# A change to a kernel

A Trainium2 kernel in raw Bass. Each change is traced through the code before it is run; then its result is given, and at the end why.

## The inputs

From the reference program:

~~~python
D_MODEL = 1024
BATCH = 1
SEQ = 256
DEPTH = 2
EPS = 1e-6
A_GROUPS = 4
A_GROUP_DIM = 128
A_CHUNK = 128
A_WIDTH = A_GROUPS * A_GROUP_DIM
B_WINDOWS = (2, 4, 8, 16)
B_GROUPS = 4
B_GROUP_DIM = 128
B_WIDTH = B_GROUPS * B_GROUP_DIM
C_HEADS = 8
C_HEAD = 64
C_WIDTH = C_HEADS * C_HEAD
C_DECAY_LORA = 64
C_AAA_LORA = 64
C_GATE_LORA = 128
C_LORA = C_DECAY_LORA + C_AAA_LORA + C_GATE_LORA
C_PROJ = 3 * C_WIDTH + C_LORA
C_GN_EPS = 64e-5
D_HEADS = 8
D_HEAD = 64
D_WIDTH = D_HEADS * D_HEAD
D_GROUPS = 2
D_STATE = 128
D_CONV = 4
D_CHUNK = 128
D_CONV_DIM = D_WIDTH + 2 * D_GROUPS * D_STATE
N_BRANCH = 4
BRANCH_WIDTH = 512
IN_SPLITS = (2 * A_WIDTH, B_WIDTH, C_PROJ, D_WIDTH, D_CONV_DIM, D_HEADS, N_BRANCH * D_MODEL)
IN_DIM = sum(IN_SPLITS)
D_FF = 3584
N_EXPERTS = 8
TOP_K = 2
N_DENSE = (DEPTH + 1) // 2
N_MOE = DEPTH // 2
kernel_name = 'hybrid_gated_4mixer_moe_trunk'
F32 = jnp.float32
~~~

The reference program's inputs, by name, type and shape:

~~~text
x: float32 [1, 256, 1024]
norm_mix_g: float32 [2, 1024]
w_in: float32 [2, 1024, 8968]
a_ln_g: float32 [2, 512]
a_ln_b: float32 [2, 512]
a_w_s: float32 [2, 4, 128, 128]
a_b_s: float32 [2, 4, 128]
b_w_pool: float32 [2, 4, 128, 128]
b_scale: float32 [2, 512]
c_mix: float32 [2, 1792]
c_w0: float32 [2, 512]
c_w2: float32 [2, 64, 512]
c_a0: float32 [2, 512]
c_a2: float32 [2, 64, 512]
c_g2: float32 [2, 128, 512]
c_k_k: float32 [2, 512]
c_k_a: float32 [2, 512]
c_r_k: float32 [2, 8, 64]
c_ln_g: float32 [2, 512]
c_ln_b: float32 [2, 512]
d_conv_w: float32 [2, 4, 1024]
d_conv_b: float32 [2, 1024]
d_dt_bias: float32 [2, 8]
d_a_log: float32 [2, 8]
d_skip: float32 [2, 8]
d_norm_g: float32 [2, 512]
w_branch: float32 [2, 4, 512, 1024]
w_out: float32 [2, 1024, 1024]
norm_ffn_g: float32 [2, 1024]
ffn_w_gate: float32 [1, 1024, 3584]
ffn_w_up: float32 [1, 1024, 3584]
ffn_w_down: float32 [1, 3584, 1024]
moe_router: float32 [1, 1024, 8]
moe_w_gate: float32 [1, 8, 1024, 3584]
moe_w_up: float32 [1, 8, 1024, 3584]
moe_w_down: float32 [1, 8, 3584, 1024]
norm_final_g: float32 [1024]
~~~

## The kernel

This version passes the check below. Parts that the changes do not touch are left out, as marked.

~~~python
from contextlib import ExitStack
import concourse.bass as bass
from concourse import mybir
F32 = mybir.dt.float32
F32R = mybir.dt.float32r
ALU = mybir.AluOpType
ACT = mybir.ActivationFunctionType
AX_X = mybir.AxisListType.X
P = 128
T = 256
D = 1024
DT = D // P
L = 2
NCH = T // P
# ... lines 15 to 17 left out
H = 8
# ... lines 19 to 28 left out
FLOOR = 1e-24
# ... lines 30 to 33 left out
N_SLOTS = 5
HALF = 1024
MERGE_ORDER = [0, 1, 3, 2]
# ... lines 37 to 49 stand in the diff
N_GU = FT
N_DOWN = DT * FT // BLK
# ... lines 52 to 69 left out
CC, _n = {}, 0
for _name, _k in CC_LIST:
    CC[_name] = _n
    _n += _k
NCC = _n
# ... lines 75 to 81 left out
NSW = _n
NREP = 3 * 512
# ... lines 84 to 93 stand in the diff
    for _v in range(LEVELS):
        _b = _r0 + 6 * _v
        if _v:
            M_USES += [(f"z0{_v - 1}{_c}", (_b - 2) % 4), (f"z1{_v - 1}{_c}", (_b - 1) % 4)]
        M_USES += [(f"t0{_v}{_c}", _b % 4), (f"t1{_v}{_c}", (_b + 1) % 4)]
        _n = "x" if _v < LEVELS - 1 else "z"
        M_USES += [(f"{_n}0{_v}{_c}", (_b + 2) % 4), (f"{_n}1{_v}{_c}", (_b + 3) % 4)]
# ... lines 101 to 107 stand in the diff
    G_USES += [(("gate", _s, 0), 0), (("gate", _s, 1), 1), (("pj", _s, 0), 2), (("pj", _s, 1), 3)]
G_USES += [(("gate", 6, 0), 0), (("gate", 6, 1), 1), (("gate", 7, 0), 2), (("gate", 7, 1), 3),
# ... lines 110 to 113 left out
    for stage, bank in uses:
        total[bank] += 1
        assert stage not in plan
# ... lines 117 to 119 left out
SIDE_AT, _n = {}, 0
for _name, _k in SIDE:
    SIDE_AT[_name] = (_n, _n + _k)
    _n += _k
SIDE_END = _n
G_PLAN, G_TOTAL = bank_plan(G_USES)
def trunk(nc, x_in, stream, pp_in, cc_in, sw_in, rep_in, out):
    with ExitStack() as ctx:
        def sb(name, shape):
            return ctx.enter_context(nc.sbuf_tensor(name, shape, F32))
        def sem(name):
            return ctx.enter_context(nc.semaphore(name))
        x = sb("x", [P, DT, T])
        h_at = -(-nc.sbuf_base // 32) * 32
        h = sb("h", [P, DT, T])
        h_high = ctx.enter_context(nc.sbuf_tensor("h_high", [P, DT, T], F32R))
        ring_at = -(-nc.sbuf_base // 32) * 32
# ... lines 137 to 142 stand in the diff
        rstd = sb("rstd", [P, T])
        rms = sb("rms", [P, T])
        small = sb("small", [P, 256])
        arena_at = -(-nc.sbuf_base // 32) * 32
        arena = sb("arena", [P, 31336])
        def part(name, at, shape):
# ... lines 149 to 154 left out
        def tiles(at, n, w=T):
            return area(at, n * w).rearrange("p (n t) -> p n t", n=n)
# ... lines 157 to 162 left out
        def along(ap, w):
            return ap.unsqueeze(2).to_broadcast([ap.shape[0], ap.shape[1], w])
        ident, ones, heads = const("ident"), const("ones"), const("heads")
# ... lines 166 to 195 left out
        nb = tiles(15976, 4)
        ka = tiles(17000, 4)
# ... lines 198 to 205 left out
        tt = tiles(9744, H, P)
        bv = tiles(10792, 4)
        gg = tiles(11816, 4)
        oo = tiles(6144, 4)
        dif = tiles(20072, CT)
        w_log, c_sum, aa, kk = (tiles(20072 + i * 1024, 4) for i in range(4))
# ... lines 212 to 217 stand in the diff
        mg = [tiles(12840, 2), tiles(13352, 2), h[:, 4:6, :], h[:, 6:8, :]]
        mg_low = [part("mg_low0", 12840, [2, T]), part("mg_low1", 13352, [2, T])]
        mg_low += [nc.alloc_sbuf_tensor_at(f"mg_low{i}", [P, 2, T], F32R, offset=h_at + 4 * 512 * i) for i in (2, 3)]
        mg_high = part("mg_high", 15976, [DT, T])
        def sg_of(step, i):
            return area(4096 + 512 * i, 512) if step == STEPS - 1 else sg[:, i, :]
# ... lines 224 to 268 left out
        v_seq = sem("v_seq")
# ... lines 270 to 272 left out
        S = {n: sem(n) for n in (
            "conv_done conv_silu dt_raw dt_exp cs_ready seg_ready seg_exp "
            "mt_ready d_endraw d_endexp xde_ready er_ready csc_ready yd_ready ydsq "
            "v_stats v_std vn_ready wm_ready ya_ready pooled zc_mixed lora_ready "
# ... lines 277 to 283 stand in the diff
            eng.wait_ge(m_filled[bank], l * M_TOTAL[bank] + n)
        def m_free(eng, l, stage):
            bank, n = M_PLAN[stage]
            if l * M_TOTAL[bank] + n > 1:
                eng.wait_ge(m_drained[bank], l * M_TOTAL[bank] + n - 1)
        def m_done(eng, l, stage):
            bank, n = M_PLAN[stage]
            eng.wait_ge(m_drained[bank], l * M_TOTAL[bank] + n)
# ... lines 292 to 298 left out
        def mb(stage):
            return mbank[M_PLAN[stage][0]]
# ... lines 301 to 334 left out
            def add(self, ins, s):
                ins.then_inc(s, 1)
                self.n[id(s)] = self.n.get(id(s), 0) + 1
            def step(self, ins, s=None):
                s = s or self.own
                self.add(ins, s)
                self.eng.wait_ge(s, self.n[id(s)])
        block = ctx.enter_context(nc.Block())
        @block.sync
        def _(sp):
            first = CC["ident"]
            sp.dma_start(x[:, :, :], x_in).then_inc(x_loaded, 16)
            sp.dma_start(cc[:, 0:first], cc_in[:, 0:first]).then_inc(consts_in, 16)
            sp.dma_start(pp[:, :, :], pp_in).then_inc(consts_in, 16)
            for s in range(RING):
                sp.dma_start(ring[:, s, :], stream[s]).then_inc(landed[s], 16)
                if s == 1:
                    sp.dma_start(sw[:, :], sw_in[0]).then_inc(layer_in, 16)
                    sp.dma_start(cc[:, first:N_KEPT], cc_in[:, first:N_KEPT]).then_inc(all_consts_in, 16)
                    counts = cc_in[:, CC["count"]:CC["count"] + 4 * T].rearrange("p (g t) -> p g t", g=4)
                    sp.dma_start(early[:, :, :], counts[:, :, 0:EARLY]).then_inc(all_consts_in, 16)
                    sp.dma_start(rep[:, :], rep_in[0]).then_inc(layer_in, 16)
# ... lines 357 to 373 left out
        def _(pe):
            pe.wait_ge(consts_in, 32)
            def mm(o, a, b, start=True, stop=True):
                return pe.matmul(o, a, b, start=start, stop=stop, skip_group_check=True)
# ... lines 378 to 384 left out
            def fill(l, stage, last):
                last.then_inc(m_filled[M_PLAN[stage][0]], 1)
            def feature_sum(l, stage, mat, src, n, scale=1):
                m_free(pe, l, stage)
                for j in range(n):
                    last = mm(mb(stage)[:, 0:T], mat, src[:, j, :], j == 0, j == n - 1)
                fill(l, stage, last)
            def two_banks(l, name, lhs, rhs):
                for i in range(2):
                    m_free(pe, l, f"{name}{i}")
# ... lines 395 to 400 stand in the diff
                    last = pe.transpose(mb(stage)[:, i * P:(i + 1) * P], src, ident)
                fill(l, stage, last)
            def project(l, lo, hi):
                for n in range(lo, hi):
# ... lines 405 to 423 left out
                    else:
                        g_free(pe, l, (name, i))
                        for j in range(2):
                            for k in range(DT):
                                if n == 0 and j == 0 and k % 2 == 0:
                                    pe.wait_ge(S["h_split"], 8 * l + k // 2 + 1)
# ... lines 430 to 515 left out
            def mixer_c(l):
                def side(point):
                    merge_quarters(l, *SIDE_AT[point])
# ... lines 519 to 522 left out
                two_banks(l, "cw", lambda j: w2[:, j * P:(j + 1) * P], lambda j: zc[0:64, 12, 1:T + 1])
                two_banks(l, "ca", lambda j: a2[:, j * P:(j + 1) * P], lambda j: zc[64:P, 12, 1:T + 1])
# ... lines 525 to 536 stand in the diff
                turn(l, "nt", [nb[:, j, 0:P] for j in range(4)])
                for c in range(NCH):
# ... lines 539 to 624 left out
                    if c == 0:
# ... lines 626 to 628 left out
                        for hd in range(H):
                            o = mb("S")[half(hd), (hd // 2) * 64:(hd // 2 + 1) * 64]
                            mm(o, kbt[:, 0, hd * 64:(hd + 1) * 64], cv[:, 0, hd * 64:(hd + 1) * 64], True, False)
                            last = mm(o, kbt[:, 1, hd * 64:(hd + 1) * 64], ub[:, hd * 64:(hd + 1) * 64], False, True)
                        fill(l, "S", last)
                side("mu")
                m_done(pe, l, "O1")
# ... lines 636 to 642 stand in the diff
                return half_slot(l, m, b), half_ring(ring_low, l, m, b)
            def merge_quarters(l, lo, hi):
                for n in range(lo, hi):
                    (step, unit), part = MERGE_CHUNKS[n // 4], n % 4
                    half, quarter = part // 2, part % 2
# ... lines 648 to 654 left out
                    else:
                        branch = MERGE_ORDER[step // 2]
                        if part == 0:
                            pe.wait_ge(S["y_low_ready"], 2 * (4 * l + step // 2 + 1))
# ... lines 659 to 665 left out
            def merge(l):
                merge_quarters(l, SIDE_END, 12 * STEPS)
                for i, b in ((0, 0), (1, 0), (0, 1), (1, 1), (2, 0), (2, 1), (3, 0), (3, 1)):
# ... lines 669 to 671 left out
                    for j in range(2):
                        for k in range(4):
                            kt = 4 * b + k
                            if i == 0 and j == 0 and k % 2 == 0:
                                pe.wait_ge(S["mg_low_ready"], 4 * l + kt // 2 + 1)
# ... lines 677 to 686 left out
            def ffn_split():
                low = [ring_low[:, i, :].rearrange("p (b m) -> p b m", b=BLK) for i in range(RING)]
                high = [w_high[:, i, :].rearrange("p (b m) -> p b m", b=BLK) for i in range(2)]
                for s in range(FT):
# ... lines 691 to 693 left out
                    for j in range(2):
                        for k in range(DT):
                            if s == 0 and j == 0 and k % 2 == 0:
                                pe.wait_ge(S["h_split"], 4 + k // 2 + 1)
# ... lines 698 to 750 left out
            def experts():
# ... lines 752 to 754 left out
                with pe.Fori(0, E) as e:
                    groups = e * GROUPS
                    for n in range(N_FFN):
# ... lines 758 to 765 left out
                        for k in range(4):
                            if n < N_GU:
                                bank = gbank[2 * (n // 4 % 2) + n % 4 // 2]
                                kt = 4 * (n % 2) + k
                                last = three(bank[0:CAP, :], hg_high[:, kt, :], hg_low[:, kt, :], wh[:, k, :], wl[:, k, :],
                                             kt == 0, kt == DT - 1)
                            else:
                                kt = 2 * (n - N_GU) + k // 2
# ... lines 774 to 872 left out
        def _(act):
# ... lines 874 to 877 left out
            gn_eps = cc[:, CC["gn_eps"]:CC["gn_eps"] + 1]
            def drain(l, stage, ins):
                q.add(ins, m_drained[M_PLAN[stage][0]])
# ... lines 881 to 887 left out
            def evacuate(l, units):
                for unit in units:
                    name, i = unit
                    act.wait_ge(chunks_used, unit_chunk(l, unit) + 1)
                    src = gb(unit)[:, :]
# ... lines 893 to 912 left out
            def mixer_d(l):
# ... lines 914 to 918 left out
                drain(l, "bt", A(btok[:, :, :], mb("bt")[:, 0:T].rearrange("p (g n) -> p g n", g=2), ACT.Copy))
# ... lines 920 to 928 left out
                drain(l, "st", A(st[:, :, :], mb("st")[:, :].rearrange("p (g n) -> p g n", g=2), ACT.Copy))
# ... lines 930 to 936 left out
                drain(l, "dn", A(rms[:, :], mb("dn")[:, 0:T], ACT.Sqrt, scale=1.0 / 512, bias=eps))
# ... lines 938 to 940 left out
            def mixer_b(l):
                for i in range(2):
                    filled(act, l, f"b{i}")
                    for j in range(2):
                        ins = A(yB[:, 2 * i + j, :], mb(f"b{i}")[:, j * T:(j + 1) * T], ACT.Copy, scale=par(l, "b_scale", 2 * i + j))
                        (q.add(ins, a_seq) if j == 0 else drain(l, f"b{i}", ins))
            def mixer_c(l):
                def side(first, last=None):
                    gates(l, SIDE_AT[first][0], SIDE_AT[last or first][1])
# ... lines 950 to 957 left out
                for name, dst, bias in (("cw", w_log, "w0"), ("ca", aa, "a0")):
                    for i in range(2):
                        filled(act, l, f"{name}{i}")
                        for j in range(2):
                            ins = A(dst[:, 2 * i + j, :], mb(f"{name}{i}")[:, j * T:(j + 1) * T], ACT.Sigmoid,
                                    bias=par(l, bias, 2 * i + j))
                            (q.add(ins, a_seq) if j == 0 else drain(l, f"{name}{i}", ins))
                for i in range(2):
# ... lines 966 to 988 stand in the diff
                        if v:
                            side(f"t{v}{c}")
                        for g in range(2):
                            st_ = f"z{g}{v - 1}{c}" if v else f"zi{g}{c}"
                            filled(act, l, st_)
                            drain(l, st_, A(zz[:, 4 * g:4 * g + 4, :], mb(st_)[:, :].rearrange("p (i t) -> p i t", i=4), ACT.Copy))
# ... lines 995 to 997 left out
                    if c == 0:
                        act.wait_ge(S["ab_ready"], l + 1)
                    else:
                        filled(act, l, "S")
                    for i in range(2):
                        drain(l, f"W{i}{c}", A(wb[:, i * T:(i + 1) * T], mb(f"W{i}{c}")[:, 0:T], ACT.Copy))
                    side(f"U{c}")
                    filled(act, l, f"U{c}")
                    drain(l, f"U{c}", A(ub, mb(f"U{c}")[:, :], ACT.Copy))
                    side(f"O{c}")
                    filled(act, l, f"O{c}")
                    drain(l, f"O{c}", A(oo[:, :, c * P:(c + 1) * P], mb(f"O{c}")[:, :].rearrange("p (j t) -> p j t", j=4), ACT.Copy))
                side("mu")
# ... lines 1011 to 1020 stand in the diff
                    m, b = n // 2, n % 2
                    c = chunk0(l) + NZ + m
                    act.wait_ge(landed[c % RING], 16 * (c // RING + 1))
                    half_free(act, l, m, b)
                    A(half_slot(l, m, b), half_ring(ring, l, m, b), ACT.Copy).then_inc(z_high_ready, 1)
                    highs[0] += 1
            highs = [0]
            def y_split(l, branch):
                for i in range(2):
# ... lines 1030 to 1032 left out
                    A(y_high[:, two, :], (yA, yB, yC, yD)[branch][:, two, :], ACT.Copy).then_inc(S["y_high_ready"], 1)
            def gates(l, lo, hi):
# ... lines 1035 to 1041 stand in the diff
                    n = 2 * step + i
                    unit = ("gate", step, i)
                    act.wait_ge(chunks_used, unit_chunk(l, unit) + 1)
                    if step < STEPS - 1 and 2 * STEPS * l + n > 1:
                        act.wait_ge(merged, 2 * STEPS * l + n - 1)
# ... lines 1047 to 1061 left out
            def split_h(n):
                for i in range(4):
                    act.wait_ge(h_ready, DT * n + 2 * i + 2)
                    A(h_high[:, 2 * i:2 * i + 2, :], h[:, 2 * i:2 * i + 2, :], ACT.Copy).then_inc(S["h_split_high"], 1)
# ... lines 1066 to 1079 left out
            def gathered():
                for i in range(2):
                    A(hg_high[:, 4 * i:4 * i + 4, :], mbank[i][:, 0:4 * CAP].rearrange("p (j s) -> p j s", j=4), ACT.Copy)\
                        .then_inc(S["hg_high_ready"], 1)
            def output():
                for i in range(2):
                    A(ytok[:, i * 512:(i + 1) * 512], mbank[2 + i][0:CAP, :], ACT.Copy).then_inc(S["y_ready"], 1)
            def experts():
                act.wait_ge(S["hg_filled"], 2)
                gathered()
                with act.Fori(0, E) as e:
                    groups = e * GROUPS
                    for n in range(N_FFN):
# ... lines 1093 to 1096 left out
                        if n == 2:
                            act.wait_ge(chunks_used, e * N_FFN + MOE0)
                            act.wait_ge(S["back_filled"], e * 4)
                            act.wait_ge(S["zeroed"], 2)
                            output()
                        if n % 4 == 0 and 4 <= n <= N_GU:
                            g = n // 4 - 1
                            act.wait_ge(chunks_used, e * N_FFN + (MOE0 + n - 2))
                            A(sil_tok[:, g % 2, :], gbank[2 * (g % 2)][0:CAP, :], ACT.Silu).then_inc(S["silu_tok"], 1)
                        if n >= 9 and (n - 9) % 4 == 0 and n <= 33:
                            g = (n - 9) // 4
                            act.wait_ge(S["hid_turned"], groups + (g + 1))
                            A(eu_high[:, 4 * g:4 * g + 4, :], mbank[g % 2][:, 0:4 * CAP].rearrange("p (j s) -> p j s", j=4), ACT.Copy)\
                                .then_inc(S["eu_high_ready"], 1)
                        if n == 39:
                            act.wait_ge(S["hg_filled"], e * 2 + 4)
                            gathered()
                act.wait_ge(chunks_used, N_CHUNKS)
                act.wait_ge(S["back_filled"], 4 * E)
# ... lines 1116 to 1121 left out
            for l in range(L):
                if l == 0:
                    act.wait_ge(x_loaded, 16)
                norm(lambda i: act.wait_ge(ffn_drained, FT + i + 1) if l else None, lambda: filled(act, l, "norm1"),
                     lambda ins: drain(l, "norm1", ins), lambda: (z_high(l, 0), z_high(l, 1)))
# ... lines 1127 to 1132 left out
                    evacuate(l, Z_UNITS[n:n + 1])
                mixer_d_dt(l)
# ... lines 1135 to 1140 stand in the diff
                    m_done(act, l, "S")
# ... lines 1142 to 1149 stand in the diff
                if l == 0:
                    act.dma_start(rep[:, :], rep_in[1]).then_inc(layer_in, 16)
                    act.wait_ge(chunks_used, unit_chunk(l, ("pj", 7, 0)) + 1)
                    high(0)
                norm(lambda i: act.wait_ge(x_mixed, N_OUT * l + i + 1), lambda: filled(act, l, "norm2"), lambda ins: drain(l, "norm2", ins),
# ... lines 1155 to 1177 left out
        def _(pool):
# ... lines 1179 to 1181 left out
            for l in range(L):
# ... lines 1183 to 1202 left out
                for n in range(4, 12):
                    pool.wait_ge(S["gated"], 8 * l + n - 3)
                    pool.wait_ge(merged, 2 * STEPS * l + n)
                    G.tensor_tensor(mg[n % 4], sg_of(n // 2, n % 2).rearrange("p (j t) -> p j t", j=2), mg[n % 4], ALU.add).then_inc(merged, 1)
        @block.vector
        def _(dve):
# ... lines 1209 to 1211 left out
            def marker():
                return V.tensor_copy(small[:, 60:61], small[:, 61:62])
            q.step(V.memset(small[:, 60:62], 0.0))
            dve.wait_ge(consts_in, 32)
            def drain(stage, ins):
                q.add(ins, m_drained[M_PLAN[stage][0]])
# ... lines 1218 to 1235 left out
            def mixer_d_conv(l):
                for i in range(4):
                    g_done(dve, l, ("xbc", i))
                for k in range(4):
                    z_low(l, 8 + k)
                    for j in range(8):
# ... lines 1242 to 1244 left out
                        else:
                            ins = V.scalar_tensor_tensor(conv[:, j, :], xbc[:, j, k:k + T], w, conv[:, j, :], ALU.mult, ALU.add)
# ... lines 1247 to 1252 left out
            def mixer_d(l):
# ... lines 1254 to 1297 left out
                for c in range(NCH):
                    filled(dve, l, f"yd{c}")
                    for j in range(4):
                        ins = V.scalar_tensor_tensor(yD[:, j, c * P:(c + 1) * P], conv[:, j, c * P:(c + 1) * P], par(l, "skip", j),
                                                     mb(f"yd{c}")[:, j * P:(j + 1) * P], ALU.mult, ALU.add)
                        (q.add(ins, v_seq) if j < 3 else drain(f"yd{c}", ins))
                m_done(dve, l, "yd1")
                m_done(dve, l, "yd0")
                dve.wait_ge(v_seq, q.n[id(v_seq)])
# ... lines 1307 to 1312 left out
                for j in range(4):
                    ins = V.scalar_tensor_tensor(yD[:, j, :], yD[:, j, :], par(l, "norm_d", j), rstd[:, :], ALU.mult, ALU.mult)
# ... lines 1315 to 1332 left out
            def mixer_a_out(l):
                for i in range(2):
                    g_done(dve, l, ("u", i))
                for c in range(NCH):
                    filled(dve, l, f"a{c}")
                    y = yA[:, :, c * P:(c + 1) * P]
                    drain(f"a{c}", TT(y, mb(f"a{c}")[:, :].rearrange("p (g t) -> p g t", g=4),
                                      rep[:, 1024:1536].rearrange("p (g t) -> p g t", g=4), ALU.add))
                    m_done(dve, l, f"a{c}")
                    q.step(TT(y, y, u[:, :, c * P:(c + 1) * P], ALU.mult), S["ya_ready"])
# ... lines 1343 to 1350 stand in the diff
                now = zc[:, :, 1:T + 1]
                q.step(TT(dif[:, :, :], zc[:, :, 0:T], now, ALU.subtract))
                for j in range(CT):
                    ins = V.scalar_tensor_tensor(zc[:, j, 1:T + 1], dif[:, j, :], par(l, "mix", j), zc[:, j, 1:T + 1], ALU.mult, ALU.add)
                    (q.add(ins, v_seq) if j < CT - 1 else q.step(ins, S["zc_mixed"]))
                dve.wait_ge(v_seq, q.n[id(v_seq)])
# ... lines 1357 to 1360 left out
                dve.wait_ge(v_seq, q.n[id(v_seq)])
# ... lines 1362 to 1366 left out
                dve.wait_ge(S["reset_ready"], l + 1)
                flat = lambda ap: ap.rearrange("p j t -> p (j t)")
                q.step(V.tensor_tensor_scan(flat(c_sum), reset, flat(w_log), 0.0, ALU.mult, ALU.add))
                by_chunk = lambda ap: flat(ap).rearrange("p (n t) -> p n t", t=P)
# ... lines 1371 to 1376 left out
                m_done(dve, l, "ca0")
                m_done(dve, l, "ca1")
                for j in range(4):
                    q.add(V.tensor_scalar(k2[:, j, :], aa[:, j, :], -1.0, par(l, "k_a", j), ALU.add, ALU.mult), v_seq)
                dve.wait_ge(v_seq, q.n[id(v_seq)])
# ... lines 1382 to 1395 stand in the diff
                    if j < 3:
                        q.add(ins, v_seq)
# ... lines 1398 to 1416 stand in the diff
                    filled(dve, l, f"bo{i}")
# ... lines 1418 to 1424 stand in the diff
                        four = slice(4 * g, 4 * g + 4)
                        filled(dve, l, f"n{g}{c}")
                        if c and g == 0:
                            filled(dve, l, "O0")
                        drain(f"n{g}{c}", TT(xx[:, four, :], mb(f"n{g}{c}")[:, :].rearrange("p (i t) -> p i t", i=4), over(const("low2"), 4), ALU.mult))
# ... lines 1430 to 1432 left out
                    for slot in S_ORDER:
                        st_ = f"s{slot}{c}"
                        filled(dve, l, st_)
                        drain(st_, TT(sc[:, slot, :, :].rearrange("p (b a) t -> p b (a t)", b=2), mb(st_)[:, :].rearrange("p (b f) -> p b f", b=2), over(mask, 2), ALU.mult))
# ... lines 1437 to 1439 left out
                    for lv in range(LEVELS):
                        off = cc[:, CC["off"] + lv * P:CC["off"] + (lv + 1) * P]
                        for g in range(2):
                            four = slice(4 * g, 4 * g + 4)
                            filled(dve, l, f"t{g}{lv}{c}")
                            src = mb(f"t{g}{lv}{c}")[:, :].rearrange("p (i t) -> p i t", i=4)
                            drain(f"t{g}{lv}{c}", TT(tt[:, four, :], src, over(off, 4), ALU.mult))
# ... lines 1447 to 1449 left out
                        for g in range(2):
# ... lines 1451 to 1457 left out
                            drain(st_, TT(to[:, four, :], mb(st_)[:, :].rearrange("p (i t) -> p i t", i=4), to[:, four, :], ALU.add))
# ... lines 1459 to 1461 left out
                    if c == 0:
                        filled(dve, l, "S")
                        drain("S", TT(s0[:, :, :], mb("S")[:, 0:256].rearrange("p (j f) -> p j f", j=4), along(small[:, 28:32], 64), ALU.mult))
# ... lines 1465 to 1469 left out
                for i in range(2):
                    filled(dve, l, f"mu{i}")
                filled(dve, l, "mu1")
                for i in range(2):
                    o2 = oo[:, 2 * i:2 * i + 2, :].rearrange("p j t -> p (j t)")
# ... lines 1475 to 1488 stand in the diff
                for i in range(2):
                    m_done(dve, l, f"bo{i}")
                    m_done(dve, l, f"cg{i}")
                z_lows(l, 44)
                q.step(TT(oo[:, :, :], oo[:, :, :], bv[:, :, :], ALU.add))
                for i in range(2):
# ... lines 1495 to 1501 stand in the diff
                    m, b = n // 2, n % 2
                    lows[0] += 1
                    dve.wait_ge(z_high_ready, lows[0])
                    TT(half_ring(ring_low, l, m, b), half_ring(ring, l, m, b), half_slot(l, m, b), ALU.subtract).then_inc(z_low_ready, 1)
            lows = [0]
            def y_lows(l, branch):
                for i in range(2):
                    dve.wait_ge(S["y_high_ready"], 2 * (4 * l + MERGE_ORDER.index(branch)) + i + 1)
                    two = slice(2 * i, 2 * i + 2)
                    TT(y_low[branch][:, two, :], (yA, yB, yC, yD)[branch][:, two, :], y_high[:, two, :], ALU.subtract).then_inc(S["y_low_ready"], 1)
            def products(l, lo, hi):
                for n in range(2 * STEPS):
# ... lines 1514 to 1519 stand in the diff
                            q.add(TT(mg[n], gb(unit)[:, :].rearrange("p (j t) -> p j t", j=2), sg_of(step, i).rearrange("p (j t) -> p j t", j=2),
                                     ALU.mult), g_drained[G_PLAN[unit][0]])
# ... lines 1522 to 1529 stand in the diff
                            dve.wait_ge(merged, 2 * STEPS * l + n)
                            q.add(TT(mg[n % 4], sg_of(step, i).rearrange("p (j t) -> p j t", j=2), mg[n % 4], ALU.add), merged)
                            if i == 1:
                                for p in (n % 4 - 1, n % 4):
# ... lines 1534 to 1540 stand in the diff
                    dve.wait_ge(chunks_used, unit_chunk(l, unit) + 1)
                    x2 = x[:, 2 * i:2 * i + 2, :]
                    q.add(TT(x2, gb(unit)[:, :].rearrange("p (j t) -> p j t", j=2), x2, ALU.add), g_drained[G_PLAN[unit][0]])
                    g_done(dve, l, unit)
                    q.add(marker(), x_mixed)
# ... lines 1546 to 1549 left out
            def split_h(n):
                for i in range(4):
                    dve.wait_ge(S["h_split_high"], 4 * n + i + 1)
                    two = slice(2 * i, 2 * i + 2)
                    TT(h_low[i // 2][:, 2 * (i % 2):2 * (i % 2) + 2, :], h[:, two, :], h_high[:, two, :], ALU.subtract).then_inc(S["h_split"], 1)
# ... lines 1555 to 1558 left out
            def dense():
                for n in range(FT):
# ... lines 1561 to 1564 left out
                    TT(gu_tmp, gbank[n % 4][:, T:2 * T], sil[:, n % 7, :], ALU.mult).then_inc(S["gu_part"], 1)
                    dve.wait_ge(S["gu_part"], n * 2 + 1)
                    V.tensor_copy(gu_high[:, n, :], gu_tmp).then_inc(S["gu_part"], 1)
                    dve.wait_ge(S["gu_part"], n * 2 + 2)
# ... lines 1569 to 1607 left out
            def experts():
# ... lines 1609 to 1613 left out
                with dve.Fori(0, E) as e:
                    groups = e * GROUPS
                    for n in range(N_FFN):
# ... lines 1617 to 1627 left out
                        if n >= 6 and (n - 6) % 4 == 0 and n <= 30:
# ... lines 1629 to 1632 left out
                            TT(hid_tok[:, g % 2, :], gbank[2 * (g % 2) + 1][0:CAP, :], sil_tok[:, g % 2, :], ALU.mult)\
                                .then_inc(S["hid_ready"], 1)
                        if n >= 10 and (n - 10) % 4 == 0 and n <= 34:
                            g = (n - 10) // 4
                            dve.wait_ge(S["eu_high_ready"], groups + (g + 1))
                            TT(eu_low[:, 4 * g:4 * g + 4, :], mbank[g % 2][:, 0:4 * CAP].rearrange("p (j s) -> p j s", j=4),
                               eu_high[:, 4 * g:4 * g + 4, :], ALU.subtract).then_inc(S["eu_ready"], 1)
                        if n == 40:
                            dve.wait_ge(S["hg_high_ready"], e * 2 + 4)
# ... lines 1642 to 1687 left out
            for l in range(L):
                z_low(l, 0)
                norm(lambda: m_done(dve, l, "norm1"), lambda k: par(l, "norm_mix", k), h_ready)
                dve.wait_ge(h_ready, 2 * DT * l + DT)
                split_h(2 * l)
# ... lines 1693 to 1698 stand in the diff
                mixer_a(l)
                mixer_d(l)
# ... lines 1701 to 1710 left out
                else:
# ... lines 1712 to 1714 left out
                    dve.wait_ge(S["back_drained"], 4 * E + 4)
# ... lines 1716 to 1729 left out
def kernel(x, norm_mix_g, w_in, a_ln_g, a_ln_b, a_w_s, a_b_s, b_w_pool, b_scale, c_mix, c_w0, c_w2, c_a0, c_a2, c_g2,
# ... lines 1731 to 1777 left out
    rep = np.zeros((L, P, NREP), np.float32)
# ... lines 1779 to 1799 left out
    cc = np.zeros((P, NCC), np.float32)
# ... lines 1801 to 1814 left out
~~~

## The check

Each version is built for the chip and then run in the instruction-level simulator with its race detector on. The run must end, and the outputs must be finite and agree with the reference within bounds. A version can fail by a data race, a semaphore race, a deadlock, NaN or inf, wrong values, a read of memory that it has not written, or a refusal by the build. The simulator fills memory that was never written with NaN and refuses most reads of bytes that still belong to an earlier tile.

## Change 1, to the kernel above

~~~diff
--- before.py
+++ after.py
@@ -37,13 +37,13 @@
 STEPS = 8
 N_MERGE = 3 * STEPS
 MERGE_CHUNKS = [(_s, _u) for _s in range(STEPS - 2) for _u in range(3)] + [(6, 0), (6, 1), (7, 0), (7, 1), (6, 2), (7, 2)]
-SIDE = [("cw", 8), ("ss", 4), ("bo", 8), ("kt", 8)]
+SIDE = [("cw", 8), ("ss", 4), ("bo", 8), ("sr", 4), ("kt", 4)]
 for _c in range(2):
     SIDE += [(f"s1{_c}", 1), (f"s2{_c}", 1), (f"s3{_c}", 1)]
     for _v in range(6):
         SIDE += [(f"t{_v}{_c}", 1), (f"z{_v}{_c}", 1 + (_v > 1))]
     SIDE += [(f"U{_c}", 1), (f"O{_c}", 1)]
-SIDE += [("mu", 4), ("va", 4)]
+SIDE += [("mu", 4), ("va", 4), ("vr", 4)]
 N_OUT = DT // 2
 N_LATE = N_MERGE + N_OUT
 N_MIX = NZ + N_LATE
@@ -84,10 +84,10 @@
 M_USES = ([("norm1", 0), ("dt", 1), ("cb", 2), ("xt0", 3), ("xt1", 0), ("bt", 1), ("dtT", 2)]
           + [(f"row{i}", (3 + i) % 4) for i in range(4)]
           + [("st", 3), ("yd0", 0), ("yd1", 1), ("a0", 2), ("a1", 3), ("dn", 0), ("b0", 1), ("b1", 2)]
-          + [("cw0", 3), ("cw1", 0), ("ca0", 1), ("ca1", 2), ("cg0", 3), ("cg1", 0), ("ss0", 1), ("ss1", 2),
-             ("bo0", 3), ("bo1", 0), ("vt0", 1), ("vt1", 2), ("kt", 3), ("nt", 0)])
+          + [("cw0", 3), ("cw1", 0), ("ca0", 1), ("ca1", 2), ("cg0", 3), ("cg1", 0), ("ss", 1),
+             ("bo0", 2), ("bo1", 3), ("vt0", 0), ("vt1", 1), ("sr0", 2), ("sr1", 3), ("kt", 0), ("nt", 1)])
 for _c in range(NCH):
-    _r = 2 * _c
+    _r = 2 * _c + 1
     _r0 = _r + 1
     M_USES += [(f"n0{_c}", (_r + 1) % 4), (f"n1{_c}", (_r + 2) % 4)] + [(f"s{_h}{_c}", (_r + 3 + _i) % 4) for _i, _h in enumerate(S_ORDER)]
     M_USES += [(f"zi0{_c}", (_r + 3) % 4), (f"zi1{_c}", _r % 4)]
@@ -101,7 +101,7 @@
     M_USES += [(f"W0{_c}", (_r0 + 2) % 4), (f"W1{_c}", (_r0 + 3) % 4), (f"U{_c}", _r0 % 4), (f"O{_c}", (_r0 + 1) % 4)]
     if _c == 0:
         M_USES += [("S", (_r0 + 2) % 4)]
-M_USES += [("mu0", 1), ("mu1", 2), ("va0", 3), ("va1", 0)]
+M_USES += [("mu0", 2), ("mu1", 3), ("va", 0), ("vr0", 1), ("vr1", 2)]
 M_USES += [("norm2", 0)]
 G_USES = [((u, i), n % 4) for n, (u, i) in enumerate(Z_UNITS)]
 for _s in range(STEPS - 2):
@@ -137,6 +137,7 @@
         ring = sb("ring", [P, RING, CW])
         cc = sb("cc", [P, N_KEPT])
         early = sb("early", [P, 4, EARLY])
+        by_head = sb("by_head", [P, 4, H])
         pp = sb("pp", [P, L, NPP])
         sw = sb("sw", [P, NSW])
         rep = sb("rep", [P, NREP])
@@ -212,6 +213,7 @@
         e_in, e_neg, e_ex = (tiles(7696 + i * 1024, 4) for i in range(3))
         k2 = tiles(10792, 4)
         reset = area(8720, 1024)
+        spread = rep[0:H, 1024:1536]
         tmp1 = tiles(18024, 4)
         tmp2 = tiles(19048, 4)
         sg = rep[:, 0:1024].rearrange("p (b f) -> p b f", b=2)
@@ -277,7 +279,7 @@
             "cum_ready e_ready kr_ready krsq ss_ready ss_sqrt rk_ready ab_ready x_ready "
             "s0_ready cent osq yc_ready gated b_done logits_top probs comb_ready crow_ready "
             "out_ready ffn_x combs_done places rows_done tok_done htok_done flag_ready put_ready back_ready "
-            "reset_ready y_high_ready y_low_ready mg_high_ready mg_low_ready hg_filled hg_high_ready hg_ready silu_tok hid_ready hid_turned eu_high_ready eu_ready y_ready zeroed back_filled back_drained h_split h_split_high gu_part").split()}
+            "by_head_ready spread_ready sr_ready vr_ready reset_ready y_high_ready y_low_ready mg_high_ready mg_low_ready hg_filled hg_high_ready hg_ready silu_tok hid_ready hid_turned eu_high_ready eu_ready y_ready zeroed back_filled back_drained h_split h_split_high gu_part").split()}
         flag = ctx.enter_context(nc.sbuf_tensor("flag", [P, 2], mybir.dt.int32))
         def filled(eng, l, stage):
             bank, n = M_PLAN[stage]
@@ -395,6 +397,13 @@
                     for j in (2 * i, 2 * i + 1):
                         last = mm(mb(f"{name}{i}")[:, (j % 2) * T:(j % 2 + 1) * T], lhs(j), rhs(j))
                     fill(l, f"{name}{i}", last)
+            def head_sums(l, stage, src):
+                m_free(pe, l, stage)
+                for j in range(4):
+                    last = mm(mb(stage)[0:H, 0:T], by_head[:, j, :], src[:, j, :], j == 0, j == 3)
+                fill(l, stage, last)
+            def over_heads(l, name):
+                two_banks(l, name, lambda j: spread[:, j * P:(j + 1) * P], lambda j: rstd[0:H, :])
             def turn(l, stage, parts):
                 m_free(pe, l, stage)
                 for i, src in enumerate(parts):
@@ -525,12 +534,17 @@
                 two_banks(l, "cg", lambda j: sw[:, SW["g2"] + j * P:SW["g2"] + (j + 1) * P], lambda j: zc[:, 13, 1:T + 1])
                 side("ss")
                 pe.wait_ge(S["krsq"], l + 1)
-                two_banks(l, "ss", lambda j: heads, lambda j: tmp1[:, j, :])
+                pe.wait_ge(S["by_head_ready"], 1)
+                head_sums(l, "ss", tmp1)
                 side("bo")
                 pe.wait_ge(S["rk_ready"], l + 1)
                 two_banks(l, "bo", lambda j: heads, lambda j: tmp2[:, j, :])
                 for c in range(NCH):
                     turn(l, f"vt{c}", [zc[:, 8 + j, 1 + c * P:1 + (c + 1) * P] for j in range(4)])
+                side("sr")
+                pe.wait_ge(S["spread_ready"], l + 1)
+                pe.wait_ge(S["sr_ready"], l + 1)
+                over_heads(l, "sr")
                 side("kt")
                 pe.wait_ge(S["ab_ready"], l + 1)
                 turn(l, "kt", [ka[:, j, 0:P] for j in range(4)])
@@ -636,7 +650,10 @@
                 two_banks(l, "mu", lambda j: heads, lambda j: oo[:, j, :])
                 side("va")
                 pe.wait_ge(S["osq"], l + 1)
-                two_banks(l, "va", lambda j: heads, lambda j: tiles(7696, 4)[:, j, :])
+                head_sums(l, "va", tiles(7696, 4))
+                side("vr")
+                pe.wait_ge(S["vr_ready"], l + 1)
+                over_heads(l, "vr")
             ys = [yA, yB, yC, yD]
             def halves(l, m, b):
                 pe.wait_ge(z_low_ready, 2 * (l * N_LATE + m) + b + 1)
@@ -966,23 +983,24 @@
                     filled(act, l, f"cg{i}")
                     drain(l, f"cg{i}", A(gg[:, 2 * i:2 * i + 2, :], mb(f"cg{i}")[:, :].rearrange("p (j t) -> p j t", j=2), ACT.Copy))
                 side("ss")
-                act.wait_ge(S["ss_ready"], l + 1)
-                q.add(A(tmp1[:, :, :], tmp1[:, :, :], ACT.Sqrt), S["ss_sqrt"])
+                filled(act, l, "ss")
+                m_done(act, l, "ss")
+                q.add(A(rstd[0:H, :], rstd[0:H, :], ACT.Sqrt), S["ss_sqrt"])
                 side("bo")
                 act.wait_ge(S["cum_ready"], l + 1)
                 q.add(A(e_in[:, :, :], c_sum[:, :, :], ACT.Exp), S["e_ready"])
                 q.add(A(e_neg[:, :, :], c_sum[:, :, :], ACT.Exp, scale=-1.0), S["e_ready"])
                 q.add(A(e_ex[:, :, :], w_log[:, :, :], ACT.Exp), S["e_ready"])
                 q.add(A(small[:, 28:32], small[:, 28:32], ACT.Exp), S["e_ready"])
-                act.wait_ge(S["ab_ready"], l + 1)
-                m_done(act, l, "bo1")
                 for c in range(NCH):
                     filled(act, l, f"vt{c}")
                     drain(l, f"vt{c}", A(cv[:, c, :], mb(f"vt{c}")[:, :], ACT.Copy))
-                side("kt")
+                side("sr")
+                z_highs(l, SIDE_AT["kt"][0] // 2 + N_SLOTS)
                 for i, name in enumerate(("kt", "nt")):
                     filled(act, l, name)
                     drain(l, name, A(kbt[:, i, :], mb(name)[:, :], ACT.Copy))
+                side("kt")
                 for c in range(NCH):
                     side(f"s1{c}", f"s3{c}")
                     for v in range(LEVELS):
@@ -1011,10 +1029,9 @@
                 act.wait_ge(S["cent"], 2 * (l + 1))
                 q.add(A(tiles(7696, 4)[:, :, :], oo[:, :, :], ACT.Square), S["osq"])
                 side("va")
-                for i in range(2):
-                    filled(act, l, f"va{i}")
-                    drain(l, f"va{i}", A(tiles(8720, 4)[:, 2 * i:2 * i + 2, :], mb(f"va{i}")[:, :].rearrange("p (j t) -> p j t", j=2),
-                                         ACT.Sqrt, scale=1.0 / 64, bias=gn_eps))
+                filled(act, l, "va")
+                drain(l, "va", A(rstd[0:H, :], mb("va")[0:H, 0:T], ACT.Sqrt, scale=1.0 / 64, bias=gn_eps[0:H]))
+                side("vr")
             def z_highs(l, upto):
                 while highs[0] < 2 * l * N_LATE + min(upto, 2 * N_LATE):
                     n = highs[0] - 2 * l * N_LATE
@@ -1035,7 +1052,7 @@
                 for q4 in range(lo, hi):
                     (step, i), part = MERGE_CHUNKS[q4 // 4], q4 % 4
                     z_highs(l, q4 // 2 + N_SLOTS)
-                    if (step, i) == (6, 2) and part == 0:
+                    if (step, i) == (7, 1) and part == 3:
                         y_split(l, 2)
                     if part < 3 or i == 2:
                         continue
@@ -1135,6 +1152,7 @@
                 evacuate(l, Z_UNITS[10:12])
                 mixer_d(l)
                 mixer_b(l)
+                z_highs(l, N_SLOTS)
                 evacuate(l, Z_UNITS[18:])
                 mixer_c(l)
                 if l == 0:
@@ -1142,8 +1160,9 @@
                     act.wait_ge(S["ya_ready"], NCH)
                     act.dma_start(sw[:, :], sw_in[1]).then_inc(layer_in, 16)
                 gates(l, SIDE_END, 12 * STEPS)
-                z_highs(l, 2 * N_MERGE + N_SLOTS)
                 for i in range(4):
+                    if i == 2:
+                        z_highs(l, 2 * N_MERGE + N_SLOTS)
                     act.wait_ge(merged, 2 * STEPS * l + 13 + i)
                     A(mg_high[:, 2 * i:2 * i + 2, :], mg[i], ACT.Copy).then_inc(S["mg_high_ready"], 1)
                 z_highs(l, 2 * N_LATE)
@@ -1343,8 +1362,11 @@
             def mixer_c(l):
                 def side(first, last=None):
                     products(l, SIDE_AT[first][0], SIDE_AT[last or first][1])
+                z_lows(l, N_SLOTS)
                 y_lows(l, 0)
-                z_lows(l, 5)
+                for c in range(NCH):
+                    m_done(dve, l, f"a{c}")
+                q.step(V.tensor_copy(spread.rearrange("p (h m) -> p h m", h=H), along(ident[0:H, 0:H], 64)), S["spread_ready"])
                 for i in range(CT // 2):
                     g_done(dve, l, ("c", i))
                 dve.wait_ge(S["pooled"], l + 1)
@@ -1382,14 +1404,8 @@
                 for j in range(4):
                     q.add(V.scalar_tensor_tensor(k2[:, j, :], k2[:, j, :], 1.0, k[:, j, :], ALU.add, ALU.mult), v_seq)
                 dve.wait_ge(v_seq, q.n[id(v_seq)])
-                for i in range(2):
-                    filled(dve, l, f"ss{i}")
-                filled(dve, l, "ss1")
-                for i in range(2):
-                    drain(f"ss{i}", V.tensor_scalar(tmp1[:, 2 * i:2 * i + 2, :], mb(f"ss{i}")[:, :].rearrange("p (j t) -> p j t", j=2),
-                                                    FLOOR, None, ALU.max))
-                for i in range(2):
-                    m_done(dve, l, f"ss{i}")
+                filled(dve, l, "ss")
+                drain("ss", V.tensor_scalar(rstd[0:H, :], mb("ss")[0:H, 0:T], FLOOR, None, ALU.max))
                 z_lows(l, 10)
                 for j in range(4):
                     ins = V.scalar_tensor_tensor(tmp2[:, j, :], r[:, j, :], par(l, "r_k", j), k2[:, j, :], ALU.mult, ALU.mult)
@@ -1398,19 +1414,23 @@
                     else:
                         q.step(ins, S["rk_ready"])
                 dve.wait_ge(v_seq, q.n[id(v_seq)])
-                q.step(marker(), S["ss_ready"])
                 side("ss", "bo")
+                dve.wait_ge(S["ss_sqrt"], l + 1)
+                q.step(V.reciprocal(rstd[0:H, :], rstd[0:H, :]), S["sr_ready"])
                 z_lows(l, 12)
-                dve.wait_ge(S["ss_sqrt"], l + 1)
-                q.step(V.reciprocal(tmp1[:, :, :], tmp1[:, :, :]))
-                z_lows(l, 14)
-                q.step(TT(kk[:, :, :], kk[:, :, :], tmp1[:, :, :], ALU.mult))
                 dve.wait_ge(S["e_ready"], 4 * (l + 1))
                 arj = ar.rearrange("p j c a t -> p (j c) a t")
-                q.add(TT(arj[:, :, 0, :], by_chunk(kk), by_chunk(e_ex), ALU.mult), v_seq)
                 rc = r.rearrange("p j (c t) -> p j c t", c=NCH)
                 q.add(TT(ar[:, :, :, 1, :], rc, e_in.rearrange("p j (c t) -> p j c t", c=NCH), ALU.mult), v_seq)
                 q.add(TT(ka[:, :, :], k2[:, :, :], e_neg[:, :, :], ALU.mult), v_seq)
+                z_lows(l, 14)
+                for i in range(2):
+                    filled(dve, l, f"sr{i}")
+                    drain(f"sr{i}", TT(kk[:, 2 * i:2 * i + 2, :], mb(f"sr{i}")[:, :].rearrange("p (j t) -> p j t", j=2),
+                                       kk[:, 2 * i:2 * i + 2, :], ALU.mult))
+                for i in range(2):
+                    m_done(dve, l, f"sr{i}")
+                q.add(TT(arj[:, :, 0, :], by_chunk(kk), by_chunk(e_ex), ALU.mult), v_seq)
                 q.step(V.scalar_tensor_tensor(flat(aa), flat(kk), -1.0, flat(aa), ALU.mult, ALU.mult))
                 q.step(TT(nb[:, :, :], aa[:, :, :], e_neg[:, :, :], ALU.mult), S["ab_ready"])
                 for i in range(2):
@@ -1418,7 +1438,7 @@
                     drain(f"bo{i}", TT(bv[:, 2 * i:2 * i + 2, :], mb(f"bo{i}")[:, :].rearrange("p (j t) -> p j t", j=2),
                                        v[:, 2 * i:2 * i + 2, :], ALU.mult))
                 z_lows(l, 16)
-                side("kt")
+                side("sr", "kt")
                 mask = cc[:, CC["strict_up"]:CC["strict_up"] + 2 * P]
                 for c in range(NCH):
                     for g in range(2):
@@ -1475,14 +1495,17 @@
                     drain(f"mu{i}", V.scalar_tensor_tensor(o2, mb(f"mu{i}")[:, :], -1.0 / 64, o2, ALU.mult, ALU.add))
                     m_done(dve, l, f"mu{i}")
                     q.add(marker(), S["cent"])
-                z_lows(l, SIDE_AT["va"][1] // 2 + 3)
-                side("mu", "va")
-                m_done(dve, l, "va0")
-                m_done(dve, l, "va1")
-                va = tiles(8720, 4)
-                q.step(V.reciprocal(va[:, :, :], va[:, :, :]))
-                z_lows(l, SIDE_END // 2 + 5)
-                q.step(TT(oo[:, :, :], oo[:, :, :], va[:, :, :], ALU.mult))
+                z_lows(l, SIDE_AT["va"][1] // 2 + 2)
+                m_done(dve, l, "va")
+                q.step(V.reciprocal(rstd[0:H, :], rstd[0:H, :]), S["vr_ready"])
+                side("mu", "vr")
+                z_lows(l, SIDE_END // 2 + 3)
+                for i in range(2):
+                    filled(dve, l, f"vr{i}")
+                    drain(f"vr{i}", TT(oo[:, 2 * i:2 * i + 2, :], mb(f"vr{i}")[:, :].rearrange("p (j t) -> p j t", j=2),
+                                       oo[:, 2 * i:2 * i + 2, :], ALU.mult))
+                for i in range(2):
+                    m_done(dve, l, f"vr{i}")
                 for j in range(4):
                     q.add(V.tensor_scalar(oo[:, j, :], oo[:, j, :], par(l, "ln_g", j), par(l, "ln_b", j), ALU.mult, ALU.add), v_seq)
                 dve.wait_ge(v_seq, q.n[id(v_seq)])
@@ -1495,7 +1518,7 @@
                     two = slice(2 * i, 2 * i + 2)
                     q.add(TT(yC[:, two, :], oo[:, two, :], gg[:, two, :], ALU.mult), S["yc_ready"])
                 y_lows(l, 2)
-                z_lows(l, 46)
+                z_lows(l, 48)
             def z_lows(l, upto):
                 while lows[0] < 2 * l * N_LATE + min(upto, 2 * N_LATE):
                     n = lows[0] - 2 * l * N_LATE
@@ -1514,6 +1537,8 @@
                     step, i = n // 2, n % 2
                     if lo < 4 * MERGE_CHUNKS.index((step, 2)) + 4 <= hi:
                         unit = ("pj", step, i)
+                        if n in (12, 14):
+                            z_lows(l, n + 38)
                         dve.wait_ge(chunks_used, unit_chunk(l, unit) + 1)
                         g_done(dve, l, ("gate", step, i))
                         if n < 4:
@@ -1522,8 +1547,6 @@
                         else:
                             q.add(TT(sg_of(step, i), gb(unit)[:, :], sg_of(step, i), ALU.mult), g_drained[G_PLAN[unit][0]])
                         g_done(dve, l, unit)
-                        if n in (12, 14):
-                            z_lows(l, 48 + (n - 12))
                         if n < 12:
                             q.add(marker(), merged if n < 4 else S["gated"])
                         else:
@@ -1534,7 +1557,7 @@
                                     dve.wait_ge(S["mg_high_ready"], 4 * l + p + 1)
                                     TT(mg_low[p][:, :, :], mg[p], mg_high[:, 2 * p:2 * p + 2, :], ALU.subtract).then_inc(S["mg_low_ready"], 1)
             def merge(l):
-                products(l, SIDE_AT["va"][1], 12 * STEPS)
+                products(l, SIDE_END, 12 * STEPS)
                 z_lows(l, 2 * N_LATE)
                 for i in range(N_OUT):
                     unit = ("out", i)
@@ -1693,6 +1716,11 @@
                 for n in range(1, 8):
                     z_low(l, n)
                 dve.wait_ge(all_consts_in, 32)
+                if l == 0:
+                    q.step(V.memset(by_head[:, :, :], 0.0))
+                    for j in range(4):
+                        ins = V.tensor_copy(by_head[:, j, 2 * j:2 * j + 2], cc[:, CC["heads"]:CC["heads"] + P:64])
+                        (q.step(ins, S["by_head_ready"]) if j == 3 else q.add(ins, v_seq))
                 mixer_d_dt(l)
                 mixer_d_conv(l)
                 mixer_d_decay(l)
~~~

### Trace

**Step 1. The diff in order.**
- `SIDE`: `kt` 8 becomes `sr` 4 plus `kt` 4, and `vr` 4 is appended.
- `M_USES`: `ss0`/`ss1` become one `ss` (bank 1). `bo0`, `bo1`, `vt0`, `vt1` move to 2, 3, 0, 1. New `sr0`, `sr1` use 2, 3, and `kt`, `nt` use 0, 1. `_r` gains 1. `mu0`, `mu1`, `va`, `vr0`, `vr1` use 2, 3, 0, 1, 2.
- SBUF: new `by_head` [128, 4, 8]. `spread` is a view of `rep[0:8, 1024:1536]`.
- Semaphores: `by_head_ready`, `spread_ready`, `sr_ready`, `vr_ready`.
- PE: `head_sums` and `over_heads` are added. `ss` and `va` become [8, 256] sums, and `sr` and `vr` are broadcasts read from `rstd[0:8]`.
- ACT: `ss` Sqrt runs on `rstd[0:H]`, the waits on `ab_ready` and `bo1` before `vt` go away, `va` drains to `rstd[0:H]`, and `z_highs` and `y_split` calls move.
- DVE: `spread` copy, `ss` drain to `rstd`, reciprocal, `sr` drains into `kk`, `ar`/`ka` reordered, `vr` drains into `oo`, `z_lows` moves, and `by_head` is built at l = 0.

**Step 2. Is the bank rotation consistent?** After `nt` on 1, chunk 0 has `_r = 1`: `n00` on 2, `n10` on 3, the first `s` on 0. `_r0 = 2` gives `U0` on 2, `O0` on 3, `S` on 0. Chunk 1 has `_r = 3`, so `n01` is on 0. `_r0 = 4` gives `W01` on 2, `W11` on 3, `U1` on 0, `O1` on 1, then `mu0` on 2. `va` precedes `norm2` on bank 0. The rotation is the old one advanced by one.

**Step 3. New operands.** `by_head[:, j, :]` is [128, 8] against `src[:, j, :]` [128, 256], with output `mb(stage)[0:H, 0:T]`, [8, 256], 1 KiB in one bank. The broadcast has `spread[:, j*P:(j+1)*P]` [8, 128] and `rstd[0:H, :]` [8, 256], giving [128, 256], and two of those fill one bank. `along(ident[0:H, 0:H], 64)` is [8, 8, 64], which matches `spread` as (h m). The stride-64 slice of `heads` yields two columns, matching `2*j:2*j+2`. All operands start at partition 0. The shapes hold.

**Step 4. Who writes the new names?** `by_head` is cleared by a `q.step`, filled by four copies, and the fourth raises `by_head_ready`. PE waits for 1. The first three copies go to `v_seq` without a PE wait of their own. The Trainium skill describes the VectorE queue as strict FIFO but warns that DRAIN is no visibility fence. Later DVE waits on `v_seq` come before `krsq` is raised in code that is partly left out, so this is not a finding here. `spread` overwrites `rep` columns that `mixer_a_out` reads. Both `a{c}` drains are awaited with `m_done`, and PE waits on `spread_ready`.

**Step 5. PE order in mixer_c.** The order is `cw`, `ca`, `cg`, `ss`, `bo`, `vt0`, `vt1`, `sr`, `kt`, `nt`. Each fill first runs `m_free`, which waits for `m_drained[bank] >= l*M_TOTAL[bank] + n - 1`: every earlier use of that bank must have been drained. By bank, the relevant tails are:
- bank 0: `cg1`, `vt0`, `kt`
- bank 1: `ca0`, `ss`, `vt1`, `nt`
- bank 2: `ca1`, `bo0`, `sr0`
- bank 3: `cg0`, `bo1`, `sr1`

So `sr0` is the direct successor of `bo0` on bank 2. The question is whether `bo0` is drained before anything waits for `sr0`.

**Step 6. DVE order.** After `drain("ss", ...)` come `rk_ready`, `side("ss", "bo")`, the wait on `ss_sqrt`, `V.reciprocal(...)` raising `sr_ready`, the wait on `e_ready`, and the `ar` and `ka` products. Then:

`for i in range(2): filled(dve, l, f"sr{i}"); drain(f"sr{i}", ...)`

Next come `m_done` for both `sr`, the `aa` and `nb` steps that raise `ab_ready`, and only then the unchanged loop `for i in range(2): filled(dve, l, f"bo{i}")` with `drain(f"bo{i}", TT(bv[...]...))`. The printed context places that loop directly after the `ab_ready` line.

**Step 7. The counts at l = 0.** Let `bo0` be use number n on bank 2, so `sr0` is n + 1. When `ca1` is drained by ACT, `m_drained[2] = n - 1`, which lets PE fill `bo0`, and `m_filled[2]` becomes n. PE then fills `bo1`. `vt0` needs `cg1` drained (ACT does this before `side("ss")`), and `vt1` needs `ss` drained (DVE has done it). PE passes `side("sr")`, `spread_ready` and `sr_ready`, then enters `two_banks(l, "sr", ...)`. `m_free(pe, 0, "sr0")` asks for `m_drained[2] >= n`, but the value is n - 1.

DVE stands at `filled(dve, 0, "sr0")`, which needs `m_filled[2] >= n + 1`. PE has issued only n. DVE cannot reach the `bo0` drain, whose increment would release PE.

**Step 8. Can another increment break this?** `m_drained` is raised by the stage that owns the bank. Uses of bank 2 after `sr0` (`n00` and onward) need `sr0` first. ACT never drains `bo`: its removed line was `m_done(act, l, "bo1")`, only a wait. The left-out DVE lines inside this stretch are none, since the hunk prints lines 1398 to 1416 whole and line 1417 is the `filled` for `bo`. In `side("ss", "bo")`, `products` adds only to `g_drained`, `merged` or `gated`. Nothing supplies the missing unit.

In the old plan `kt` on bank 3 followed `bo0`. PE waited for `ab_ready` there and DVE drained `bo` just after it, so that order was satisfiable. The new `sr` fill lies before `ab_ready` and closes a cycle.

**Step 9. What else stands still?** ACT drains `vt0` and `vt1`, runs `side("sr")` and `z_highs`, then waits at `filled(act, l, "kt")`, which PE never issues. Nothing on ACT feeds back to `bo`.

**Step 10. Remaining places, briefly.** The `va` drain writes `rstd[0:8]` after the `sr` readers, as `sr` precedes it on PE. The `vr` stages are drained in order: `vr0` on bank 1 follows `O1`, drained by ACT, and `vr1` on bank 2 follows `mu0`, drained by DVE earlier. `y_split` moves from q4 = 88 to q4 = 87, still past `SIDE_END` = 82 if `LEVELS` is 6. `by_head` adds only 128 bytes per partition.

**Step 11. Weighing.** The cycle is PE waiting in `m_free` for the `bo0` drain while DVE waits for the `sr0` fill ahead of that drain. It depends on fixed program order in two queues, so it holds on every schedule, in the first layer, before any output is written. No other fault found is met earlier. The forecast is a deadlock in `mixer_c` at l = 0.

Verdict before the run: it deadlocks (chance of passing: 3 in 100).

### Result

The version deadlocked.

~~~text
DeadlockException: Deadlock detected!
simulate(): machine quiescent with 25 timeline(s) still parked — deadlock:
  Core 0: PE waits for ACT, ACT waits for PE.
  The program has branches, so an instruction said to be still to come may never run.
  Core 0: PE is stuck at I-1414 (Matmult, kernel.py:379): m_drained2 (Sem117) is 6 and must be >= 7. ACT I-10302 (Activation, kernel.py:1012) would add 1, but comes 20 instructions after I-10271, where ACT is stuck; 63 more instructions would add to it.
  Core 0: ACT is stuck at I-10271 (Activation, kernel.p
~~~

## Trying a fix

Step 7 found it: `m_drained2` is 6 and `sr0` needs 7, the `bo0` drain; the cut message stops in ACT's entry. Drain `bo` before `sr`, but after `ka` reads `k2`, which `bv` overlays. Same slip: DVE awaits `va` before `side("mu", "vr")`, while ACT's gate (6, 0) needs `merged` 11.

~~~diff
--- before.py
+++ after.py
@@ -1424,4 +1424,9 @@
                 q.add(TT(ar[:, :, :, 1, :], rc, e_in.rearrange("p j (c t) -> p j c t", c=NCH), ALU.mult), v_seq)
                 q.add(TT(ka[:, :, :], k2[:, :, :], e_neg[:, :, :], ALU.mult), v_seq)
+                dve.wait_ge(v_seq, q.n[id(v_seq)])
+                for i in range(2):
+                    filled(dve, l, f"bo{i}")
+                    drain(f"bo{i}", TT(bv[:, 2 * i:2 * i + 2, :], mb(f"bo{i}")[:, :].rearrange("p (j t) -> p j t", j=2),
+                                       v[:, 2 * i:2 * i + 2, :], ALU.mult))
                 z_lows(l, 14)
                 for i in range(2):
@@ -1434,8 +1439,4 @@
                 q.step(V.scalar_tensor_tensor(flat(aa), flat(kk), -1.0, flat(aa), ALU.mult, ALU.mult))
                 q.step(TT(nb[:, :, :], aa[:, :, :], e_neg[:, :, :], ALU.mult), S["ab_ready"])
-                for i in range(2):
-                    filled(dve, l, f"bo{i}")
-                    drain(f"bo{i}", TT(bv[:, 2 * i:2 * i + 2, :], mb(f"bo{i}")[:, :].rearrange("p (j t) -> p j t", j=2),
-                                       v[:, 2 * i:2 * i + 2, :], ALU.mult))
                 z_lows(l, 16)
                 side("sr", "kt")
@@ -1497,7 +1498,7 @@
                     q.add(marker(), S["cent"])
                 z_lows(l, SIDE_AT["va"][1] // 2 + 2)
+                side("mu", "vr")
                 m_done(dve, l, "va")
                 q.step(V.reciprocal(rstd[0:H, :], rstd[0:H, :]), S["vr_ready"])
-                side("mu", "vr")
                 z_lows(l, SIDE_END // 2 + 3)
                 for i in range(2):
~~~

The `bo` fills need nothing from `sr`, so their drains now release `sr0` and `sr1`; the added wait protects `k2`. The side span 70 to 82 holds only the step 5 products, finished by quarter 72, which release Pool and then ACT's gate before `va`. Bank counts and space stay equal. The risk left is a race on an overlay or on a semaphore in left-out lines, which the deadlock hid. Chance of passing: 77 in 100.

The patched version passed the check.

The run confirms that the three hunks together pass, though only in the simulator and not on a chip. It tested neither the `bo` move nor the `va` reordering alone, so the second cycle rests on the code. The patch cures the fault and keeps the compact sums and broadcasts. DVE now raises `vr_ready` after the step 5 products.

## Why change 1 failed

A bank's uses are drained in plan order, so the draining engine must reach each drain before it waits for that bank's next fill, or for anything that PE issues after that fill; the rule comes from `m_free`. Before the change, `side("mu", "va")` also stood ahead of the waits for `va0` and `va1`. An engine must issue the side work that another engine's result depends on before it waits for that result.

The waits are ordinary semaphores, so a chip would hang too; the Trainium skill's page "Debugging Trainium Hangs" lists unsatisfiable semaphore waits as a cause.

The trace in hindsight. Steps 5 to 7 decided it, and they hold. The printed part of the message names ACT's drain at line 1012, which is the `zz` drain of a later use of bank 2; DVE's entry is not printed, so its place at `sr0` comes from the code.

Step 10 was incomplete. It checked who drains each `vr` bank but not ACT's `merged` wait inside `side("va")`, and so missed the second cycle, which the patched version does not have.

Step 4 rested on left-out lines for the `by_head` copies. The patched version leaves the printed copies unchanged, and its run raised no race there in the simulator. Step 9 took ACT to be at `kt`; the printed message does not confirm the place.

To carry over. When a PSUM stage is inserted into a rotating bank plan, find the previous use of its bank and check that the draining engine reaches that drain before it waits for the new fill or for anything that PE issues after it. When a wait is moved ahead of side work, check whether the awaited engine needs that side work first.
